# A change to a kernel

A Trainium2 kernel in Tile for eight cores. Each change is traced through the code before it is run; then its result is given, and at the end why.

## The inputs

From the reference program:

~~~python
D_MODEL = 2048
BATCH = 1
SEQ = 256
DEPTH = 1
CHUNK = 64
Q_BLOCK = 128
EPS = 1e-6
DN_HEADS = 8
DN_DK = 128
DN_DV = 128
CONV_K = 4
FOX_HEADS = 8
FOX_DH = 128
DN_QK = DN_HEADS * DN_DK
DN_V = DN_HEADS * DN_DV
FOX_W = FOX_HEADS * FOX_DH
MIX_WIDTH = DN_V + FOX_W
CONV_CH = 2 * DN_QK + DN_V
IN_SIZES = (DN_QK, DN_QK, DN_V, DN_V, DN_HEADS, DN_HEADS, FOX_W, FOX_W, FOX_W, FOX_HEADS)
IN_WIDTH = 2 * DN_QK + 2 * DN_V + 2 * DN_HEADS + 3 * FOX_W + FOX_HEADS
N_GROUPS = 4
EXPERTS_PER_GROUP = 8
TOP_K = 2
D_EXPERT = 512
kernel_name = 'hybrid_deltanet_fox_hmoe_block'
_drawn_inputs = setup_float32
def setup_float32(seed: int = 0) -> dict:
    key = jax.random.key(0)
    ks = jax.random.split(key, 24)
    f32 = jnp.float32
    L, D = DEPTH, D_MODEL
    nrm = lambda k_, shape, fan: jax.random.normal(k_, shape, f32) * (fan ** -0.5)
    dt = jax.random.uniform(ks[8], (L, DN_HEADS), f32, 0.001, 0.1)
    return {
        'x': jax.random.normal(ks[0], (BATCH, SEQ, D), f32),
        'c': jax.random.normal(ks[1], (BATCH, D), f32),
        'w_ada': nrm(ks[2], (L, D, 6 * D), D),
        'b_ada': 0.01 * jax.random.normal(ks[3], (L, 6 * D), f32),
        'norm1_g': 1.0 + 0.01 * jax.random.normal(ks[4], (L, D), f32),
        'w_in': nrm(ks[5], (L, D, IN_WIDTH), D),
        'conv_w': nrm(ks[6], (L, CONV_K, CONV_CH), CONV_K),
        'a_log': jnp.log(jax.random.uniform(ks[7], (L, DN_HEADS), f32, 1.0, 16.0)),
        'dt_bias': dt + jnp.log(-jnp.expm1(-dt)),
        'dn_onorm_g': 1.0 + 0.01 * jax.random.normal(ks[9], (L, DN_DV), f32),
        'fox_f_bias': jax.random.uniform(ks[10], (L, FOX_HEADS), f32, 1.0, 3.0),
        'w_out': nrm(ks[11], (L, MIX_WIDTH, D), MIX_WIDTH),
        'norm2_g': 1.0 + 0.01 * jax.random.normal(ks[12], (L, D), f32),
        'w_router_group': nrm(ks[13], (L, D, N_GROUPS), D),
        'b_router_group': 0.01 * jax.random.normal(ks[14], (L, N_GROUPS), f32),
        'w_router_expert': nrm(ks[15], (L, D, N_GROUPS * EXPERTS_PER_GROUP), D),
        'b_router_expert': 0.01 * jax.random.normal(ks[16], (L, N_GROUPS * EXPERTS_PER_GROUP), f32),
        'w1': nrm(ks[17], (L, N_GROUPS, EXPERTS_PER_GROUP, D, D_EXPERT), D),
        'w3': nrm(ks[18], (L, N_GROUPS, EXPERTS_PER_GROUP, D, D_EXPERT), D),
        'w2': nrm(ks[19], (L, N_GROUPS, EXPERTS_PER_GROUP, D_EXPERT, D), D_EXPERT),
        'final_g': 1.0 + 0.01 * jax.random.normal(ks[20], (D,), f32),
    }
def setup_float32(seed=0):
    import zlib
    import numpy as np
    out = dict(_drawn_inputs(seed))
    spreads = {}
    factors = {'norm1_g': 3.947,
     'dn_onorm_g': 2.68,
     'norm2_g': 3.351,
     'b_router_group': 32.671,
     'b_router_expert': 3.198,
     'final_g': 32.804}
    for name, (base, spread) in spreads.items():
        noise = np.random.default_rng([zlib.crc32(name.encode()), seed]).standard_normal(out[name].shape)
        drawn = base * np.exp(spread * noise) if base else spread * noise
        out[name] = __import__('jax').numpy.asarray(drawn.astype(out[name].dtype))
    for name, factor in factors.items():
        out[name] = (out[name] * factor).astype(out[name].dtype)
    return out
def setup_inputs():
    return {k: jnp.asarray(v).astype(jnp.bfloat16) for k, v in setup_float32(0).items()}
~~~

## The kernel

This version passes the check below. Parts that the changes do not touch are left out, as marked.

~~~python
import numpy as np
import ml_dtypes
import concourse.bass as bass
import concourse.tile as tile
from concourse import mybir
F32 = mybir.dt.float32
BF = mybir.dt.bfloat16
I32 = mybir.dt.int32
AF = mybir.ActivationFunctionType
OP = mybir.AluOpType
AX = mybir.AxisListType
GROUPS = [list(range(8))]
ALL = ("core_a", "core_b", "hbm")
D = 2048
EPS = 1e-6
NEG = -1e30
DEPTH = 2
SHIFT = 0
def input_shard_spec():
    return {
        "w_out": (None, None, ALL),
        "w1": (None, ("core_a", "core_b"), "hbm", None, None),
        "w3": (None, ("core_a", "core_b"), "hbm", None, None),
        "w2": (None, ("core_a", "core_b"), "hbm", None, None),
        "a_log": (None, ALL),
        "dt_bias": (None, ALL),
        "fox_f_bias": (None, ALL),
    }
def _consts():
    p = np.arange(128)[:, None]
    f = np.arange(128)[None, :]
# ... lines 32 to 44 left out
    cb = [ident, neg_strict, neg_incl, low_incl_neg] + lvls + [tri_strict, np.ones((128, 128)), iota1]
    cb = np.concatenate([c.astype(np.float32) for c in cb], axis=1)
# ... lines 47 to 49 left out
    cf = np.concatenate([c.astype(np.float32) for c in [ident, tri_incl, np.ones((128, 128)), sel]], axis=1)
    return cb.astype(ml_dtypes.bfloat16), cf
def kernel(tc, ins, outs):
    nc = tc.nc
    v, s, g, pe, sy = nc.vector, nc.scalar, nc.gpsimd, nc.tensor, nc.sync
    def mm(out, l, r, start=True, stop=True, **kw):
        return pe.matmul(out, lhsT=l, rhs=r, start=start, stop=stop, **kw)
    cbn, cfn = _consts()
    cb_d = nc.inline_tensor(cbn, name="cb_const")
    cf_d = nc.inline_tensor(cfn, name="cf_const")
    x_in = ins["x"]
    pid = sy.partition_id()
# ... lines 62 to 67 left out
    def slot(i, name, n=8192):
        return sp_.tile([128, n], BF, name=name, tag=f"s{i}", bufs=1)
    cb = per.tile([128, cbn.shape[1]], BF, name="cb")
    cf = per.tile([128, cfn.shape[1]], F32, name="cf")
    ident_b = cb[:, 0:128]
# ... lines 73 to 77 left out
    ones_b = cb[:, 1536:1664]
    iota1 = cb[:, 1664:1728]
    ident = cf[:, 0:128]
    tri = cf[:, 128:256]
    ones = cf[:, 256:384]
    sel = cf[0:16, 384:392]
    mh = per.tile([128, 2], F32, name="mh")
    g.memset(mh[:], -0.5)
    MH = lambda ap_: mh[:, 0:ap_.shape[1]]
    att = ExitStack()
    ap = att.enter_context(tc.sbuf_pool(name="ap", bufs=1))
    a2 = att.enter_context(tc.sbuf_pool(name="a2", bufs=1))
    wo = a2.tile([128, 16, 256], BF, name="wo")
    oall = [a2.tile([128, 8, 512], BF, name=f"oall{a}") for a in range(2)]
    chain = []
    def bulk(out, in_, eng=None):
        i = (eng or sy).dma_start(out=out, in_=in_)
        if len(chain) >= DEPTH:
            tc.add_manual_dep(i.ins, chain[-DEPTH].ins.name,
                              mybir.DependencyInfo(mybir.DependencyClass.Sync, mybir.DependencyReason.DATA), reason="queue depth")
        if chain:
            tc.add_manual_dep(i.ins, chain[-1].ins.name,
                              mybir.DependencyInfo(mybir.DependencyClass.NoSync, mybir.DependencyReason.DATA), reason="queue order")
        chain.append(i)
        return i
    def after(i, j):
        tc.add_manual_dep(i.ins, j.ins.name,
                          mybir.DependencyInfo(mybir.DependencyClass.NoSync, mybir.DependencyReason.DATA), reason="order")
    def ldc(name, src, shape, eng=g, dt=BF, pool=per):
        tl = pool.tile(shape, dt, name=name)
        eng.dma_start(out=tl[:], in_=src)
        return tl
    cT = per.tile([128, 16], BF, name="cT")
    sy.dma_start(out=cT[:], in_=ins["c"][0, :].rearrange("(p k) -> p k", k=16))
    bada = per.tile([1, 6, 256], BF, name="bada")
# ... lines 113 to 115 left out
    cw = ap.tile([128, 3, 4], BF, name="cw")
# ... lines 117 to 119 left out
    al = ap.tile([128, 3], BF, name="al")
# ... lines 121 to 123 left out
    xsl = a2.tile([128, 2, 256], BF, name="xsl")
    g.dma_start(out=xsl[:], in_=x_in[0, :, bass.ds(pid_g * 256, 256)].rearrange("(t p) d -> p t d", p=128))
    n2s = per.tile([128, 2], BF, name="n2s")
    g.dma_start(out=n2s[:], in_=ins["norm2_g"][0, bass.ds(pid_g * 256, 256)].rearrange("(k p) -> p k", p=128), allow_slow_non_contiguous=True)
    fgr = per.tile([1, 256], BF, name="fgr")
    g.dma_start(out=fgr[:], in_=ins["final_g"][bass.ds(pid_g * 256, 256)].rearrange("(o n) -> o n", o=1))
    wr = per.tile([128, 2, 36], BF, name="wr")
    g.dma_start(out=wr[:, :, 0:4], in_=ins["w_router_group"][0, bass.ds(pid_g * 256, 256), :].rearrange("(k p) n -> p k n", p=128))
    g.dma_start(out=wr[:, :, 4:36], in_=ins["w_router_expert"][0, bass.ds(pid_g * 256, 256), :].rearrange("(k p) n -> p k n", p=128))
    br = per.tile([1, 36], BF, name="br")
    s.dma_start(out=br[:, 0:4], in_=ins["b_router_group"][:, :])
    s.dma_start(out=br[:, 4:36], in_=ins["b_router_expert"][:, :])
    s.dma_start(out=cb[:], in_=cb_d[:, :])
    s.dma_start(out=cf[:], in_=cf_d[:, :])
    xs_ = slot(6, "xs")
    x_sb = xs_[:, 0:4096].rearrange("p (t d) -> p t d", t=2)
    xT = xs_[:, 4096:8192].rearrange("p (k t) -> p k t", k=16)
    wada = ins["w_ada"][0].rearrange("(p k) n -> p k n", k=16)
    PARTS = (0, 1, 3, 4, 2, 5)
    wa = []
    def load_ada(gi, sl):
        tl = slot(sl, f"wa{gi}")[:].rearrange("p (j k n) -> p j k n", j=2, k=16)
        for j in range(2):
            c0 = PARTS[2 * gi + j]
            bulk(tl[:, j], wada[:, :, bass.ds(pid * 256 + c0 * D, 256)])
        wa.append(tl)
    load_ada(0, 0)
    bulk(x_sb, x_in[0].rearrange("(t p) d -> p t d", p=128))
    load_ada(1, 4)
    winX = slot(1, "winX", 16 * 515)[:].rearrange("p (k n) -> p k n", k=16)
    winY = slot(2, "winY")[:, 0:16 * 384].rearrange("p (k n) -> p k n", k=16)
    wi = ins["w_in"][0].rearrange("(k p) n -> p k n", p=128)
    WC = {}
    for nm, w_, o_, c0 in (("k", winX, 0, 1024), ("vb", winX, 384, 6160), ("q", winX, 128, 0), ("v", winX, 256, 2048),
                           ("qb", winY, 128, 4112), ("kb", winY, 256, 5136), ("z", winY, 0, 3072)):
        WC[nm] = w_[:, :, o_:o_ + 128]
        bulk(WC[nm], wi[:, :, bass.ds(pid * 128 + c0, 128)])
        if nm == "vb":
            for i, c1 in enumerate((4096, 4104, 7184)):
                sy.dma_start(out=winX[:, :, 512 + i:513 + i], in_=wi[:, :, bass.ds(pid + c1, 1)], allow_slow_non_contiguous=True)
    wvg = winX[:, :, 384:515]
    load_ada(2, 5)
    bulk(wo[:], ins["w_out"][0].rearrange("(k p) n -> p k n", p=128))
    W = {}
    def load_w(n, e, tl, dma):
        if n == "w2":
            tv = tl[:].rearrange("p (k n) -> p k n", k=4)
            src = ins[n][0, 0, e].rearrange("(k p) n -> p k n", p=128)
            h = 2
        else:
            tv = tl[:].rearrange("p (k n) -> p k n", k=16)
            src = ins[n][0, 0, e].rearrange("(k p) n -> p k n", p=128)
            h = 8
        for i in range(2):
            dma(tv[:, i * h:(i + 1) * h], src[:, i * h:(i + 1) * h])
        W[n, e] = tv
    wz = per.tile([128, 128], BF, name="wz")
    v.memset(wz[:], 0.0)
    ps = ExitStack()
    pp = ps.enter_context(tc.psum_pool(name="pp", bufs=1))
    def PS(name, shape, tag, bufs=None, dt=F32):
        return pp.tile(shape, dt, name=name, tag=tag, bufs=bufs)
    A = lambda name, shape, dt=F32: PS(name, shape, "A", 3, dt)
    B = lambda name, shape, dt=F32: PS(name, shape, "B", 3, dt)
    C = lambda name, shape, dt=F32: PS(name, shape, "C", 2, dt)
    def warm(n, name, l=None, x=None, pool=None):
        pt = C("warm" + name, [128, 512])
        for _ in range(n):
            mm(pt[:], wz[:, 0:128] if l is None else l, wz[:].unsqueeze(1).to_broadcast([128, 4, 128]) if x is None else x)
    warm(16, "a")
    sc = per.tile([128, 16], F32, name="sc")
    s.activation(sc[:], cT[:], AF.Silu)
    chl = per.tile([128, 16, 2], BF, name="chl")
    v.tensor_copy(chl[:, :, 0], sc[:])
    v.tensor_tensor(chl[:, :, 1], sc[:], chl[:, :, 0], OP.subtract)
    e0 = per.tile([1, 2], BF, name="e0")
    v.memset(e0[:, 0:1], 1.0)
    v.memset(e0[:, 1:2], 0.0)
    def modrows(gi, name):
        pt = A("pm" + name, [2, 2, 256])
        rt = ap.tile([2, 512], F32, name="rows" + name, tag="rows", bufs=2)
        for j in range(2):
            for k in range(16):
                mm(pt[:, j, :], chl[:, k, :], wa[gi][:, j, k, :], start=(k == 0), stop=False, skip_group_check=True)
            mm(pt[:, j, :], e0[:], bada[:, PARTS[2 * gi + j], :], start=False, stop=True, skip_group_check=True)
            v.tensor_copy(rt[:, j * 256:(j + 1) * 256], pt[:, j, :])
        return rt
    def allgather(dst, src, pat):
        with tc.collective(replica_groups=GROUPS, shared_outs=[dst], sems=1) as cc:
            (recv,) = cc.sems
            inc = cc.remote_dma_broadcast_einops(dst, src, remote_sem=recv, repeat=pat)
            cc.wait_inc(recv, inc, acquire=[dst])
    rowsA = modrows(0, "A")
    rall = ap.tile([16, 512], F32, name="rall", tag="rall")
    allgather(rall[:], rowsA[:], "R p c -> S (R p) c")
    pn = B("pn", [128, 2, 16], BF)
    pe.transpose(pn[:, 0, :], n1r[:], ident_b[0:16, 0:16])
    pe.transpose(pn[:, 1, :], n2r[:], ident_b[0:16, 0:16])
    n12 = per.tile([128, 2, 16], F32, name="n12")
    v.tensor_copy(n12[:], pn[:])
    for kq in range(4):
        pt = B(f"xtp{kq}", [128, 4, 256], BF)
        for kk in range(4):
            k = 4 * kq + kk
            for t in range(2):
                pe.transpose(pt[:, kk, t * 128:(t + 1) * 128], x_sb[:, t, k * 128:(k + 1) * 128], ident_b)
        (v.tensor_copy if kq % 2 else s.copy)(xT[:, 4 * kq:4 * kq + 4, :], pt[:])
    ssx = per.tile([128, 2], F32, name="ssx")
    hhl = slot(3, "hhl", 16 * 514)[:].rearrange("p (k n) -> p k n", k=16)
    for t in range(2):
        junk = hhl[:, 8 * t:8 * t + 8, 0:256]
        s.activation(junk, x_sb[:, t, :].rearrange("p (a b) -> p a b", a=8), AF.Square, accum_out=ssx[:, t:t + 1])
    rx = per.tile([128, 2], F32, name="rx")
    v.tensor_scalar(rx[:], ssx[:], 1.0 / D, EPS, OP.mult, OP.add)
    g.tensor_tensor(rx[:], rx[:], MH(rx[:]), OP.pow)
    alf = per.tile([128, 3], F32, name="alf")
    cwf = per.tile([128, 3, 4], F32, name="cwf")
    def rep(col, name, eng, tag=None, bufs=None):
        t_ = ap.tile([128, 128], F32, name=name, tag=tag or name, bufs=bufs or 1)
        eng.tensor_scalar(t_[:], ones, col, None, OP.mult)
        return t_
    def cols(rall_, name):
        pt = A("pc" + name, [128, 4, 8])
        for q in range(4):
            mm(pt[:, q, :], rall_[:, q * 128:(q + 1) * 128], sel)
        return pt[:].rearrange("p (j h) r -> p j r h", h=2)
    k2 = lambda tl: tl.rearrange("p (r h) -> p r h", h=2)
    warm(12, "b")
    pcA = cols(rall, "A")
    s1 = per.tile([128, 16], F32, name="s1")
    i_s1 = v.scalar_tensor_tensor(k2(s1[:]), pcA[:, 1], 1.0, k2(n12[:, 0, :]), OP.add, OP.mult)
    for k in range(16):
        s.activation(hhl[:, k, 0:256], xT[:, k, :], AF.Copy, scale=s1[:, k:k + 1])
        v.scalar_tensor_tensor(hhl[:, k, 256:512], xT[:, k, :], s1[:, k:k + 1], hhl[:, k, 0:256], OP.mult, OP.subtract)
        if k == 0:
            shv = hhl[:, :, 512].rearrange("p (r h) -> p r h", h=2)
            v.tensor_copy(shv, pcA[:, 0])
            v.tensor_tensor(hhl[:, :, 513].rearrange("p (r h) -> p r h", h=2), pcA[:, 0], shv, OP.subtract)
    prr = B("prr", [128, 256])
    for t in range(2):
        mm(prr[:, t * 128:(t + 1) * 128], rep(rx[:, t:t + 1], f"rrx{t}", v, "rp", 3)[:], ident)
    Rr = ap.tile([128, 256], F32, name="Rr")
    v.tensor_copy(Rr[:], prr[:])
    def projT(name, pool):
        pt = pool("pj" + name, [128, 258])
        w = WC[name]
        for k in range(16):
            mm(pt[:], w[:, k], hhl[:, k, 256:514], start=(k == 0), stop=False, skip_group_check=True)
            mm(pt[:, 0:256], w[:, k], hhl[:, k, 0:256], start=False, stop=(k == 15), skip_group_check=True)
        cc_ = ap.tile([128, 1], F32, name="cc" + name)
        v.tensor_reduce(cc_[:], pt[:, 256:258], AX.X, OP.add)
        return pt, cc_
    after(v.tensor_copy(alf[:], al[:]), i_s1)
    after(v.tensor_copy(cwf[:], cw[:]), i_s1)
    qkv = ap.tile([128, 3, 256], F32, name="qkv")
    CI = {"q": 0, "k": 1, "v": 2}
    def conv(nm):
        i = CI[nm]
        pt, cc_ = projT(nm, A)
        pad = ap.tile([128, 259], F32, name=f"pad{i}", tag="pad", bufs=2)
        v.memset(pad[:, 0:3], 0.0)
        v.tensor_tensor(pad[:, 3:259], pt[:, 0:256], Rr[:], OP.mult)
        s.activation(pad[:, 3:259], pad[:, 3:259], AF.Identity, bias=cc_[:])
        y = ap.tile([128, 256], F32, name=f"cy{i}", tag="cy", bufs=2)
        v.tensor_scalar(y[:], pad[:, 0:256], cwf[:, i, 0:1], None, OP.mult)
        for j in range(1, 4):
            v.scalar_tensor_tensor(y[:], pad[:, j:j + 256], cwf[:, i, j:j + 1], y[:], OP.mult, OP.add)
        s.activation(qkv[:, i, :], y[:], AF.Silu)
    conv("k")
    rowsB = modrows(1, "B")
    gates = ap.tile([128, 2, 3], F32, name="gates")
    vb = ap.tile([128, 2, 128], F32, name="vb")
    pvt = [A(f"pjv{t}", [128, 131]) for t in range(2)]
    pcv = C("pcv", [2, 131])
    for k in range(16):
        mm(pcv[:], hhl[:, k, 512:514], wvg[:, k], k == 0, k == 15)
        for t in range(2):
            for hl in range(2):
                mm(pvt[t][:], hhl[:, k, hl * 256 + t * 128:hl * 256 + (t + 1) * 128], wvg[:, k], start=(k == 0 and hl == 0), stop=(k == 15 and hl == 1))
    cvr = ap.tile([2, 131], F32, name="cvr")
    s.copy(cvr[:], pcv[:])
    pcb_ = C("pcbv", [128, 131])
    mm(pcb_[:], ones[0:2, :], cvr[:])
    cvb = ap.tile([128, 131], F32, name="cvb")
# ... lines 308 to 310 left out
    gx = ap.tile([128, 2, 3], F32, name="gx")
# ... lines 312 to 315 left out
    gab = ap.tile([128, 2, 3], F32, name="gab")
# ... lines 317 to 319 left out
    sp = ap.tile([128, 2, 3], F32, name="sp")
    v.scalar_tensor_tensor(sp[:], gx[:], 0.0, gab[:], OP.max, OP.add)
    nea = ap.tile([128, 1], F32, name="nea")
    s.activation(nea[:], alf[:, 0:1], AF.Exp)
    gsp = ap.tile([128, 4], F32, name="gsp")
# ... lines 325 to 328 left out
    ktok = ap.tile([128, 2, 128], F32, name="ktok")
    vtok = ap.tile([128, 2, 128], F32, name="vtok")
    def tokmaj(i, dst):
        pt = B(f"ktp{i}", [128, 2, 128])
        for t in range(2):
            pe.transpose(pt[:, t, :], qkv[:, i, t * 128:(t + 1) * 128], ident)
        s.copy(dst[:], pt[:])
# ... lines 336 to 338 left out
    gcl = ap.tile([128, 2, 4], F32, name="gcl")
    v.tensor_copy(gcl[:], pgc[:])
    gc, glast = gcl[:, 0, 0:2], gcl[:, 1, 0:2]
    fcol = ap.tile([128, 2], F32, name="fcol")
    v.tensor_copy(fcol[:, 0:1], gcl[:, 0, 2:3])
    v.tensor_tensor(fcol[:, 1:2], gcl[:, 0, 3:4], gcl[:, 1, 2:3], OP.add)
    epst = ap.tile([128, 1], F32, name="epst")
    v.memset(epst[:], EPS)
    def lognorm(i, nm):
        sq = ap.tile([128, 256], F32, name="sq" + nm, tag="sq")
        s.activation(sq[:], qkv[:, i, :], AF.Square)
        pss = B("pss" + nm, [128, 2])
        for t in range(2):
            mm(pss[:, t:t + 1], sq[:, t * 128:(t + 1) * 128], ones[:, 0:1])
        ll = ap.tile([128, 2], F32, name="ll" + nm)
        s.activation(ll[:], pss[:], AF.Ln, bias=epst[:])
        v.tensor_scalar(ll[:], ll[:], -0.5, None, OP.mult)
        return ll
    lk = lognorm(1, "k")
    cols_t = ap.tile([128, 5, 2], F32, name="cols_t")
# ... lines 359 to 361 left out
    E = [ap.tile([128, 2, 128], F32, name=f"E{t}") for t in range(2)]
    MQ = [ap.tile([128, 2, 128], F32, name=f"MQ{t}") for t in range(2)]
    def decay(t, h, col, neg, i):
        rr_ = rep(cols_t[:, col, t:t + 1], f"rc{t}{h}", v, "rp", 3)
        pe_ = B(f"pE{t}{h}", [128, 128])
        mm(pe_[:], rr_[:], ident, True, False)
        mm(pe_[:], ident_b, neg, False, True)
        s.activation(E[t][:, h, :], pe_[:], AF.Exp, bias=cols_t[:, 0, t:t + 1])
        pk = B(f"pK{t}{h}", [128, 128])
        ts = slice(t * 128, (t + 1) * 128)
        mm(pk[:], qkv[:, 1, ts], qkv[:, i, ts])
        v.tensor_tensor(MQ[t][:, h, :], pk[:], E[t][:, h, :], OP.mult)
    for t in range(2):
        decay(t, 0, 2, neg_strict, 1)
    T = [None, None]
    U = [None, None]
    X = [None, None]
    def msk_(i, t):
        m_ = ap.tile([128, 128], F32, name=f"Ms{i}{t}", tag=f"Ms{t}", bufs=3)
        (g if i > 1 else v).tensor_tensor(m_[:], MQ[t][:, 0, :], lvl[i], OP.mult)
        return m_
    for t in range(2):
        U[t] = ap.tile([128, 128], F32, name=f"U{t}")
        T[t] = ap.tile([128, 128], F32, name=f"T{t}")
        X[t] = ap.tile([128, 128], F32, name=f"X{t}")
# ... lines 387 to 410 left out
    ecol = ap.tile([128, 4, 2], F32, name="ecol")
# ... lines 412 to 414 left out
    rallB = ap.tile([16, 512], F32, name="rallB", tag="rall")
    allgather(rallB[:], rowsB[:], "R p c -> S (R p) c")
    pz, ccz = projT("z", A)
    zg = ap.tile([128, 256], F32, name="zg")
    v.tensor_tensor(zg[:], pz[:, 0:256], Rr[:], OP.mult)
    s.activation(zg[:], zg[:], AF.Silu, bias=ccz[:])
    dngf = ap.tile([128, 1], F32, name="dngf")
    v.tensor_copy(dngf[:], dng[:])
    v.tensor_scalar(zg[:], zg[:], dngf[:], None, OP.mult)
    vbt = ap.tile([128, 2, 128], F32, name="vbt", tag="vbt")
    for t in range(2):
        v.tensor_scalar(vbt[:, t, :], vtok[:, t, :], ecol[:, 2, t:t + 1], None, OP.mult)
    kd0 = ap.tile([128, 128], F32, name="kd0")
    v.tensor_scalar(kd0[:], ktok[:, 0, :], ecol[:, 0, 0:1], None, OP.mult)
    wk1 = ap.tile([128, 128], F32, name="wk1")
# ... lines 430 to 432 left out
    u0 = ap.tile([128, 128], F32, name="u0")
# ... lines 434 to 436 left out
    w1T = ap.tile([128, 128], F32, name="w1T")
# ... lines 438 to 440 left out
    S1 = ap.tile([128, 128], F32, name="S1")
# ... lines 442 to 445 left out
    vn1 = ap.tile([128, 128], F32, name="vn1")
# ... lines 447 to 449 left out
    oq = ap.tile([128, 128], F32, name="oq")
    v.tensor_scalar(oq[:], pqs[:], ecol[:, 3, 1:2], None, OP.mult)
    po = C("po", [128, 2, 128])
    mm(po[:, 0, :], MQ[0][:, 1, :], u0[:])
    mm(po[:, 1, :], MQ[1][:, 1, :], vn1[:])
    oa = ap.tile([128, 2, 128], F32, name="oa", tag="vbt")
    v.tensor_copy(oa[:, 0, :], po[:, 0, :])
    v.tensor_tensor(oa[:, 1, :], oq[:], po[:, 1, :], OP.add)
    so = ap.tile([128, 2], F32, name="so")
    jo = ap.tile([128, 128], BF, name="jo")
    for t in range(2):
        s.activation(jo[:], oa[:, t, :], AF.Square, accum_out=so[:, t:t + 1])
    ro = ap.tile([128, 2], F32, name="ro")
    v.tensor_scalar(ro[:], so[:], 1.0 / 128, EPS, OP.mult, OP.add)
    g.tensor_tensor(ro[:], ro[:], MH(ro[:]), OP.pow)
    osend = [a2.tile([128, 2, 256], BF, name=f"osend{a}") for a in range(2)]
    of = ap.tile([128, 2, 256], F32, name="of")
    pot = B("pot", [128, 256])
    for t in range(2):
        v.tensor_scalar(oa[:, t, :], oa[:, t, :], ro[:, t:t + 1], None, OP.mult)
        pe.transpose(pot[:, t * 128:(t + 1) * 128], oa[:, t, :], ident)
    v.tensor_tensor(of[:, 0, :], pot[:], zg[:], OP.mult)
    def hilo(a):
        v.tensor_copy(osend[a][:, 0, :], of[:, a, :])
        v.tensor_tensor(osend[a][:, 1, :], of[:, a, :], osend[a][:, 0, :], OP.subtract)
    hilo(0)
    pq, ccq = projT("qb", A)
    qb = ap.tile([128, 256], F32, name="qb")
    v.tensor_tensor(qb[:], pq[:, 0:256], Rr[:], OP.mult)
    v.tensor_scalar(qb[:], qb[:], ccq[:], float(128.0 ** -0.5), OP.add, OP.mult)
    pkb, cck = projT("kb", A)
    kb = ap.tile([128, 256], F32, name="kb")
    v.tensor_tensor(kb[:], pkb[:, 0:256], Rr[:], OP.mult)
    v.tensor_scalar(kb[:], kb[:], cck[:], None, OP.add)
    rf = [rep(fcol[:, t:t + 1], f"rf{t}", v) for t in range(2)]
    rsum = ap.tile([128, 2], F32, name="rsum")
    pf = [None, None]
    for t in range(2):
# ... lines 488 to 494 left out
        nm = ap.tile([128, 1], F32, name=f"nm{t}")
        v.tensor_reduce(nm[:], pl[:], AX.X, OP.max, negate=True)
        pf[t] = ap.tile([128, n], F32, name=f"pf{t}")
# ... lines 498 to 503 left out
    pT = ap.tile([128, 3, 128], F32, name="pT")
    v.tensor_copy(pT[:], ptp[:])
    pob = C("pob", [128, 2, 128])
    mm(pob[:, 0, :], pT[:, 0, :], vb[:, 0, :])
    mm(pob[:, 1, :], pT[:, 1, :], vb[:, 0, :], True, False)
    mm(pob[:, 1, :], pT[:, 2, :], vb[:, 1, :], False, True)
    ob = ap.tile([128, 2, 128], F32, name="ob")
    for t in range(2):
        v.tensor_scalar(ob[:, t, :], pob[:, t, :], rsum[:, t:t + 1], None, OP.mult)
    pobt = B("pobt", [128, 256])
    for t in range(2):
        pe.transpose(pobt[:, t * 128:(t + 1) * 128], ob[:, t, :], ident)
    s.copy(of[:, 1, :], pobt[:])
    hilo(1)
    rowsC = modrows(2, "C")
    pcB = cols(rallB, "B")
    sh2 = per.tile([128, 16], F32, name="sh2")
    s2 = per.tile([128, 16], F32, name="s2")
# ... lines 522 to 524 left out
    for j in range(2):
        for k in range(2):
            mm(pl2[:, j, k:k + 1], rowsB[:, j * 256 + k * 128:j * 256 + (k + 1) * 128], ones[0:2, 0:1])
    sh2s = per.tile([128, 2], F32, name="sh2s")
    s2s = per.tile([128, 2], F32, name="s2s")
# ... lines 530 to 533 left out
    g12 = per.tile([128, 2, 256], F32, name="g12")
# ... lines 535 to 537 left out
    fgb = per.tile([128, 256], F32, name="fgb")
    s.copy(fgb[:], pfg[:])
    wrs = per.tile([128, 2, 36], F32, name="wrs")
    wrf = per.tile([128, 2, 36], F32, name="wrf")
# ... lines 542 to 544 left out
    pay = per.tile([128, 110], F32, name="pay")
# ... lines 546 to 556 left out
    x1 = per.tile([128, 2, 256], F32, name="x1")
    x1s = per.tile([128, 366], F32, name="x1s")
    x1sb = x1s[:].bitcast(BF)
    x1T = a2.tile([128, 2, 256], F32, name="x1T")
    for t in range(2):
        pt = A(f"pmix{t}", [128, 256])
# ... lines 563 to 569 left out
        v.tensor_tensor(x1[:, t, :], x1[:, t, :], xsl[:, t, :], OP.add)
        s.copy(x1sb[:, t * 256:(t + 1) * 256], x1[:, t, :])
        jx = a2.tile([128, 256], BF, name=f"jx{t}", tag="jx")
        s.activation(jx[:], x1[:, t, :], AF.Square, accum_out=pay[:, t * 37 + 36:t * 37 + 37])
        pxt = B(f"pxt{t}", [128, 2, 128])
        for k in range(2):
            pe.transpose(pxt[:, k, :], x1[:, t, k * 128:(k + 1) * 128], ident)
        v.tensor_copy(x1T[:, :, t * 128:(t + 1) * 128], pxt[:])
        pr = B(f"pr{t}", [128, 36])
        for k in range(2):
            mm(pr[:], x1T[:, k, t * 128:(t + 1) * 128], wrs[:, k, :], k == 0, k == 1)
        v.tensor_copy(pay[:, t * 37:t * 37 + 36], pr[:])
    v.tensor_copy(x1s[:, 256:366], pay[:])
    LW = [("w1", 0, 0), ("w3", 0, 6), ("w1", 1, 4), ("w3", 1, 1), ("w1", 2, 2), ("w3", 2, 3), ("w1", 3, 5)]
    for n, e, sl in LW:
        load_w(n, e, slot(sl, f"w_{n}_{e}"), bulk)
    att.close()
    moe = ExitStack()
    w2p = moe.enter_context(tc.sbuf_pool(name="w2p", bufs=1, reuse_waits="tile"))
    m1 = moe.enter_context(tc.sbuf_pool(name="m1", bufs=1, reuse_waits="tile"))
    for n, e in (("w3", 3), ("w2", 0)):
        load_w(n, e, w2p.tile([128, 8192], BF, name=f"w_{n}_{e}"), bulk)
    x1all = m1.tile([128, 8, 366], F32, name="x1all")
    x1allb = x1all[:].bitcast(BF)
    allgather(x1all[:], x1s[:], "R p c -> S p R c")
    warm(12, "c", x1allb[:, 0, 0:128], x1allb[:, 0, 0:512])
    sump = per.tile([128, 110], F32, name="sump")
    payall = x1all[:, :, 256:366]
    v.tensor_reduce(sump[:], payall.rearrange("p r c -> p c r"), AX.X, OP.add)
    pbr = A("pbr", [128, 36])
    mm(pbr[:], ones_b[0:1, :], br[:])
    cst = per.tile([128, 36], F32, name="cst")
    v.tensor_tensor(cst[:], pbr[:], sump[:, 74:110], OP.add)
    r2 = per.tile([128, 2], F32, name="r2")
    lg = per.tile([128, 2, 36], F32, name="lg")
    mask4 = per.tile([128, 2, 4], BF, name="mask4")
    comb4 = per.tile([128, 2, 4], F32, name="comb4")
    for t in range(2):
        v.tensor_scalar(r2[:, t:t + 1], sump[:, t * 37 + 36:t * 37 + 37], 1.0 / D, EPS, OP.mult, OP.add)
        g.tensor_tensor(r2[:, t:t + 1], r2[:, t:t + 1], MH(r2[:, t:t + 1]), OP.pow)
        v.scalar_tensor_tensor(lg[:, t, :], sump[:, t * 37:t * 37 + 36], r2[:, t:t + 1], cst[:], OP.mult, OP.add)
        ng = per.tile([128, 1], F32, name=f"ng{t}")
        v.tensor_reduce(ng[:], lg[:, t, 0:4], AX.X, OP.max, negate=True)
        eg = per.tile([128, 4], F32, name=f"eg{t}")
        sg_ = per.tile([128, 1], F32, name=f"sg{t}")
        s.activation(eg[:], lg[:, t, 0:4], AF.Exp, bias=ng[:], accum_out=sg_[:])
        pen = per.tile([128, 4], F32, name=f"pen{t}")
        v.tensor_scalar(pen[:], lg[:, t, 0:4], ng[:], 0.0, OP.add, OP.is_lt)
        v.tensor_scalar(pen[:], pen[:], NEG, None, OP.mult)
        elm = per.tile([128, 4, 8], F32, name=f"elm{t}")
        v.tensor_tensor(elm[:], lg[:, t, 4:36].rearrange("p (a b) -> p a b", a=4), pen[:].unsqueeze(2).to_broadcast([128, 4, 8]), OP.add)
        mx = per.tile([128, 8], F32, name=f"mx{t}")
        v.max(mx[:], elm[:].rearrange("p a b -> p (a b)"))
        nm1 = per.tile([128, 1], F32, name=f"nm1{t}")
        v.tensor_scalar(nm1[:], mx[:, 0:1], -1.0, None, OP.mult)
        ee = per.tile([128, 32], F32, name=f"ee{t}")
        s.activation(ee[:], elm[:].rearrange("p a b -> p (a b)"), AF.Exp, bias=nm1[:])
        den = per.tile([128, 1], F32, name=f"den{t}")
# ... lines 628 to 630 left out
        msk = per.tile([128, 32], F32, name=f"msk{t}")
        v.tensor_scalar(msk[:], elm[:].rearrange("p a b -> p (a b)"), mx[:, 1:2], None, OP.is_ge)
        v.tensor_scalar(ee[:], ee[:], den[:], None, OP.mult)
        v.tensor_copy(mask4[:, t, :], msk[:, bass.ds(pid_v * 4, 4)])
        v.tensor_copy(comb4[:, t, :], ee[:, bass.ds(pid_v * 4, 4)])
    ppos = A("ppos", [128, 3, 4])
    mm(ppos[:, 0, :], tri_strict_b, mask4[:, 0, :])
    mm(ppos[:, 1, :], ones_b, mask4[:, 0, :], True, False)
    mm(ppos[:, 1, :], tri_strict_b, mask4[:, 1, :], False, True)
    mm(ppos[:, 2, :], ones_b, mask4[:, 0, :], True, False)
    mm(ppos[:, 2, :], ones_b, mask4[:, 1, :], False, True)
    pos1 = per.tile([128, 2, 4], F32, name="pos1")
    v.scalar_tensor_tensor(pos1[:], ppos[:, 0:2, :], 1.0 + SHIFT, mask4[:], OP.add, OP.mult)
    cmax = per.tile([128, 1], F32, name="cmax")
    v.tensor_reduce(cmax[:], ppos[:, 2, :], AX.X, OP.max)
    cnti = per.tile([128, 1], I32, name="cnti")
    v.tensor_scalar(cnti[:], cmax[:], float(SHIFT), None, OP.add)
    x1n_lhs = lambda t, k: x1allb[:, k // 2, t * 256 + (k % 2) * 128:t * 256 + (k % 2) * 128 + 128]
    ps.close()
    def gather(pool, posb, b, GB=4):
        Sg = m1.tile([128, 2, 4, 64], BF, name=f"Sg{b}", tag="Sg")
        for t in range(2):
            for e in range(4):
                v.tensor_scalar(Sg[:, t, e, :], iota1, posb[:, t, e:e + 1], r2[:, t:t + 1], OP.is_equal, OP.mult)
        hT = m1.tile([128, 16, 256], BF, name=f"hT{b}", tag="hT")
        for k in range(16):
            pt = pool.tile([128, 256], F32, name=f"pgt{b}_{k}", tag="gt", bufs=GB)
            for t in range(2):
                mm(pt[:], x1n_lhs(t, k), Sg[:, t].rearrange("p e s -> p (e s)"), t == 0, t == 1)
            if k % 2 == 0:
                v.tensor_scalar(hT[:, k], pt[:], s2[:, k:k + 1], sh2[:, k:k + 1], OP.mult, OP.add)
            else:
                s.activation(hT[:, k], pt[:], AF.Identity, bias=sh2[:, k:k + 1], scale=s2[:, k:k + 1])
        return hT
    def up(pool, hT, e, hid, b, UB=2):
        pgt = {}
        for n in ("w1", "w3"):
            pgt[n] = pool.tile([128, 4, 64], F32, name=f"p{n}{e}_{b}", tag="u" + n, bufs=UB)
            for ft in range(4):
                for k in range(16):
                    mm(pgt[n][:, ft, :], W[n, e][:, k, ft * 128:(ft + 1) * 128], hT[:, k, e * 64:(e + 1) * 64], k == 0, k == 15)
        us = m1.tile([128, 4, 64], BF, name=f"us{e}_{b}", tag="us", bufs=2)
        s.activation(us[:], pgt["w1"][:], AF.Silu)
        v.tensor_tensor(hid[:, e], pgt["w3"][:], us[:], OP.mult)
    def swt(pool, posb, b, GB=4):
        Sw = m1.tile([128, 2, 4, 64], BF, name=f"Sw{b}", tag="Sw")
        SwT = m1.tile([128, 2, 256], BF, name=f"SwT{b}", tag="SwT")
        for t in range(2):
            for e in range(4):
                v.tensor_scalar(Sw[:, t, e, :], iota1, posb[:, t, e:e + 1], comb4[:, t, e:e + 1], OP.is_equal, OP.mult)
        for pr_ in range(2):
            for t in range(2):
                ptt = pool.tile([128, 128], BF, name=f"pswt{b}_{pr_}{t}", tag="gt", bufs=GB)
                pe.transpose(ptt[:], Sw[:, t, 2 * pr_:2 * pr_ + 2, :].rearrange("p a b -> p (a b)"), ident_b)
                v.tensor_copy(SwT[:, pr_, t * 128:(t + 1) * 128], ptt[:])
        return SwT
    def down(pool, hid, y_sb, pr_, b, YB=2):
        py = pool.tile([128, 4, 512], F32, name=f"py{b}_{pr_}", tag="y", bufs=YB)
        for ft in range(4):
            for hf in range(2):
                e = 2 * pr_ + hf
                for cbk in range(4):
                    mm(py[64 * hf:64 * hf + 64, cbk, :], hid[:, e, ft, :], W["w2", e][:, ft, cbk * 512:(cbk + 1) * 512], ft == 0, ft == 3)
        for cbk in range(4):
            (v.tensor_copy if cbk % 2 else s.copy)(y_sb[:, pr_, cbk * 512:(cbk + 1) * 512], py[:, cbk, :])
    def combine(pool, SwT, y_sb, ypart, b, YB=2):
        for t in range(2):
            pc = pool.tile([128, 4, 512], F32, name=f"pcmb{b}_{t}", tag="y", bufs=YB)
            for cbk in range(4):
                for pr_ in range(2):
                    mm(pc[:, cbk, :], SwT[:, pr_, t * 128:(t + 1) * 128], y_sb[:, pr_, cbk * 512:(cbk + 1) * 512], pr_ == 0, pr_ == 1)
            for cbk in range(4):
                dst = ypart[:, t, cbk * 512:(cbk + 1) * 512]
                if b:
                    v.tensor_tensor(dst, pc[:, cbk, :], dst, OP.add)
                else:
                    (v.tensor_copy if cbk % 2 else s.copy)(dst, pc[:, cbk, :])
    hid = m1.tile([128, 4, 4, 64], BF, name="hid")
    with tc.psum_pool(name="pm", bufs=1) as pm:
        hT = gather(pm, pos1, 0)
        SwT = swt(pm, pos1, 0)
        for e in range(4):
            up(pm, hT, e, hid, 0)
    load_w("w2", 1, slot(0, "w_w2_1"), bulk)
    load_w("w2", 2, slot(6, "w_w2_2"), bulk)
    load_w("w2", 3, slot(4, "w_w2_3"), bulk)
    yy = slot(5, "yy")
    y_sb = yy[:, 0:4096].rearrange("p (a d) -> p a d", a=2)
    ypart = yy[:, 4096:8192].rearrange("p (t d) -> p t d", t=2)
    with tc.psum_pool(name="pd", bufs=1) as pd:
        for pr_ in range(2):
            down(pd, hid, y_sb, pr_, 0)
        combine(pd, SwT, y_sb, ypart, 0)
    nmax = nc.values_load(cnti[0:1, 0:1], min_val=0, max_val=256 + SHIFT)
    with tc.If(nmax > 64):
        with tc.psum_pool(name="po", bufs=1) as po_:
            for b in range(1, 4):
                posb = m1.tile([128, 2, 4], F32, name=f"posb{b}", tag="posb")
                v.tensor_scalar(posb[:], pos1[:], -64.0 * b, None, OP.add)
                hTb = gather(po_, posb, b, 2)
                SwTb = swt(po_, posb, b, 2)
                hidb = m1.tile([128, 4, 4, 64], BF, name=f"hid{b}", tag="hid")
                for e in range(4):
                    load_w("w1", e, slot(0, f"ow1_{b}{e}"), sy.dma_start)
                    load_w("w3", e, slot(2, f"ow3_{b}{e}"), sy.dma_start)
                    up(po_, hTb, e, hidb, b, 1)
                for pr_ in range(2):
                    load_w("w2", 2 * pr_, slot(6, f"ow2_{b}{pr_}0"), sy.dma_start)
                    load_w("w2", 2 * pr_ + 1, slot(4, f"ow2_{b}{pr_}1"), sy.dma_start)
                    down(po_, hidb, y_sb, pr_, b, 1)
                combine(po_, SwTb, y_sb, ypart, b, 1)
    ff = slot(1, "ff")
    yred = m1.tile([128, 2, 256], BF, name="yred")
    x2 = m1.tile([128, 2, 256], F32, name="x2")
    fs = [m1.tile([128, 130], F32, name=f"fs{t}") for t in range(2)]
    fall = [ff[:, 2080 * t:2080 * t + 2080].bitcast(F32).rearrange("p (r c) -> p r c", r=8) for t in range(2)]
    fallb = [ff[:, 2080 * t:2080 * t + 2080].rearrange("p (r c) -> p r c", r=8) for t in range(2)]
    ssf = m1.tile([128, 2], F32, name="ssf")
    for t in range(2):
        v.memset(fs[t][:, 128:130], 0.0)
    with tc.collective(replica_groups=GROUPS, shared_outs=[yred[:], fall[0], fall[1]], shared_ins=[ypart], sems=4) as cc:
        incs = [cc.remote_dma_broadcast_einops(yred[:, t, :], ypart[:, t, :], remote_sem=cc.sems[t], reduce="R p (S c) -> S p c", op=OP.add)
                for t in range(2)]
        for t in range(2):
            cc.wait_inc(cc.sems[t], incs[t], acquire=[yred[:, t, :]], acquire_for_writing=[ypart[:, t, :]])
            v.tensor_tensor(x2[:, t, :], yred[:, t, :], g12[:, 1, :], OP.mult)
            v.tensor_tensor(x2[:, t, :], x2[:, t, :], x1[:, t, :], OP.add)
            jx = m1.tile([128, 256], BF, name=f"jy{t}", tag="jy")
# ... lines 759 to 770 left out
        sy.dma_start(out=outs[0][0, t * 128:(t + 1) * 128, :], in_=ot.rearrange("p r c -> p (r c)"))
# ... lines 772 to 774 left out
~~~

## The check

Each version is built for the chip and then run in the instruction-level simulator with its race detector on. The run must end, and the outputs must be finite and agree with the reference within bounds. A version can fail by a data race, a semaphore race, a deadlock, NaN or inf, wrong values, a read of memory that it has not written, or a refusal by the build. The simulator fills memory that was never written with NaN and refuses most reads of bytes that still belong to an earlier tile. Tile gives a tile its slot at its first write; tiles of one tag take their slots in the order in which the code first writes them, while other ready work may be reordered; a deadlock over slots is found when the kernel is built. The race detector takes semaphore waits and drains, with what follows from them, as order. Queue order serves between TensorE's matmuls and transposes, except in the row-tile case below; on another engine it does not order a compute instruction's write after an earlier compute instruction's read, whatever the distance. It also counts as data races, when nothing orders them, two engines on one PSUM bank and 32-partition quadrant, reads included; two matmuls from different row tiles of one tiling mode into one bank and quadrant; and two Pool instructions in which different Q7 cores both read or both write the same 16 partitions, the cores being counted from each operand's start partition. A wait on an engine's compute instruction covers its earlier compute instructions. Most reads of SBUF or PSUM bytes last written under another tensor's name are refused, padding included.

## Change 1, to the kernel above

~~~diff
--- before.py
+++ after.py
@@ -90,8 +90,12 @@
     wo = a2.tile([128, 16, 256], BF, name="wo")
     oall = [a2.tile([128, 8, 512], BF, name=f"oall{a}") for a in range(2)]
     chain = []
+    hold = []
     def bulk(out, in_, eng=None):
         i = (eng or sy).dma_start(out=out, in_=in_)
+        while hold:
+            tc.add_manual_dep(i.ins, hold.pop().ins.name,
+                              mybir.DependencyInfo(mybir.DependencyClass.Sync, mybir.DependencyReason.DATA), reason="after exchange")
         if len(chain) >= DEPTH:
             tc.add_manual_dep(i.ins, chain[-DEPTH].ins.name,
                               mybir.DependencyInfo(mybir.DependencyClass.Sync, mybir.DependencyReason.DATA), reason="queue depth")
@@ -133,8 +137,6 @@
     br = per.tile([1, 36], BF, name="br")
     s.dma_start(out=br[:, 0:4], in_=ins["b_router_group"][:, :])
     s.dma_start(out=br[:, 4:36], in_=ins["b_router_expert"][:, :])
-    s.dma_start(out=cb[:], in_=cb_d[:, :])
-    s.dma_start(out=cf[:], in_=cf_d[:, :])
     xs_ = slot(6, "xs")
     x_sb = xs_[:, 0:4096].rearrange("p (t d) -> p t d", t=2)
     xT = xs_[:, 4096:8192].rearrange("p (k t) -> p k t", k=16)
@@ -148,22 +150,9 @@
             bulk(tl[:, j], wada[:, :, bass.ds(pid * 256 + c0 * D, 256)])
         wa.append(tl)
     load_ada(0, 0)
+    bulk(cb[:], cb_d[:, :])
     bulk(x_sb, x_in[0].rearrange("(t p) d -> p t d", p=128))
-    load_ada(1, 4)
-    winX = slot(1, "winX", 16 * 515)[:].rearrange("p (k n) -> p k n", k=16)
-    winY = slot(2, "winY")[:, 0:16 * 384].rearrange("p (k n) -> p k n", k=16)
-    wi = ins["w_in"][0].rearrange("(k p) n -> p k n", p=128)
-    WC = {}
-    for nm, w_, o_, c0 in (("k", winX, 0, 1024), ("vb", winX, 384, 6160), ("q", winX, 128, 0), ("v", winX, 256, 2048),
-                           ("qb", winY, 128, 4112), ("kb", winY, 256, 5136), ("z", winY, 0, 3072)):
-        WC[nm] = w_[:, :, o_:o_ + 128]
-        bulk(WC[nm], wi[:, :, bass.ds(pid * 128 + c0, 128)])
-        if nm == "vb":
-            for i, c1 in enumerate((4096, 4104, 7184)):
-                sy.dma_start(out=winX[:, :, 512 + i:513 + i], in_=wi[:, :, bass.ds(pid + c1, 1)], allow_slow_non_contiguous=True)
-    wvg = winX[:, :, 384:515]
-    load_ada(2, 5)
-    bulk(wo[:], ins["w_out"][0].rearrange("(k p) n -> p k n", p=128))
+    bulk(cf[:], cf_d[:, :])
     W = {}
     def load_w(n, e, tl, dma):
         if n == "w2":
@@ -186,10 +175,12 @@
     A = lambda name, shape, dt=F32: PS(name, shape, "A", 3, dt)
     B = lambda name, shape, dt=F32: PS(name, shape, "B", 3, dt)
     C = lambda name, shape, dt=F32: PS(name, shape, "C", 2, dt)
-    def warm(n, name, l=None, x=None, pool=None):
+    def warm(n, name, l=None, x=None, aft=None):
         pt = C("warm" + name, [128, 512])
         for _ in range(n):
-            mm(pt[:], wz[:, 0:128] if l is None else l, wz[:].unsqueeze(1).to_broadcast([128, 4, 128]) if x is None else x)
+            i = mm(pt[:], wz[:, 0:128] if l is None else l, wz[:].unsqueeze(1).to_broadcast([128, 4, 128]) if x is None else x)
+            if aft is not None:
+                after(i, aft)
     warm(16, "a")
     sc = per.tile([128, 16], F32, name="sc")
     s.activation(sc[:], cT[:], AF.Silu)
@@ -199,6 +190,7 @@
     e0 = per.tile([1, 2], BF, name="e0")
     v.memset(e0[:, 0:1], 1.0)
     v.memset(e0[:, 1:2], 0.0)
+    i_rows = [None]
     def modrows(gi, name):
         pt = A("pm" + name, [2, 2, 256])
         rt = ap.tile([2, 512], F32, name="rows" + name, tag="rows", bufs=2)
@@ -206,7 +198,7 @@
             for k in range(16):
                 mm(pt[:, j, :], chl[:, k, :], wa[gi][:, j, k, :], start=(k == 0), stop=False, skip_group_check=True)
             mm(pt[:, j, :], e0[:], bada[:, PARTS[2 * gi + j], :], start=False, stop=True, skip_group_check=True)
-            v.tensor_copy(rt[:, j * 256:(j + 1) * 256], pt[:, j, :])
+            i_rows[0] = v.tensor_copy(rt[:, j * 256:(j + 1) * 256], pt[:, j, :])
         return rt
     def allgather(dst, src, pat):
         with tc.collective(replica_groups=GROUPS, shared_outs=[dst], sems=1) as cc:
@@ -214,6 +206,22 @@
             inc = cc.remote_dma_broadcast_einops(dst, src, remote_sem=recv, repeat=pat)
             cc.wait_inc(recv, inc, acquire=[dst])
     rowsA = modrows(0, "A")
+    hold.append(i_rows[0])
+    load_ada(1, 4)
+    winX = slot(1, "winX", 16 * 515)[:].rearrange("p (k n) -> p k n", k=16)
+    winY = slot(2, "winY")[:, 0:16 * 384].rearrange("p (k n) -> p k n", k=16)
+    wi = ins["w_in"][0].rearrange("(k p) n -> p k n", p=128)
+    WC = {}
+    for nm, w_, o_, c0 in (("k", winX, 0, 1024), ("vb", winX, 384, 6160), ("q", winX, 128, 0), ("v", winX, 256, 2048),
+                           ("qb", winY, 128, 4112), ("kb", winY, 256, 5136), ("z", winY, 0, 3072)):
+        WC[nm] = w_[:, :, o_:o_ + 128]
+        bulk(WC[nm], wi[:, :, bass.ds(pid * 128 + c0, 128)])
+        if nm == "vb":
+            for i, c1 in enumerate((4096, 4104, 7184)):
+                sy.dma_start(out=winX[:, :, 512 + i:513 + i], in_=wi[:, :, bass.ds(pid + c1, 1)], allow_slow_non_contiguous=True)
+    wvg = winX[:, :, 384:515]
+    load_ada(2, 5)
+    bulk(wo[:], ins["w_out"][0].rearrange("(k p) n -> p k n", p=128))
     rall = ap.tile([16, 512], F32, name="rall", tag="rall")
     allgather(rall[:], rowsA[:], "R p c -> S (R p) c")
     pn = B("pn", [128, 2, 16], BF)
@@ -226,7 +234,7 @@
         for kk in range(4):
             k = 4 * kq + kk
             for t in range(2):
-                pe.transpose(pt[:, kk, t * 128:(t + 1) * 128], x_sb[:, t, k * 128:(k + 1) * 128], ident_b)
+                i_tr = pe.transpose(pt[:, kk, t * 128:(t + 1) * 128], x_sb[:, t, k * 128:(k + 1) * 128], ident_b)
         (v.tensor_copy if kq % 2 else s.copy)(xT[:, 4 * kq:4 * kq + 4, :], pt[:])
     ssx = per.tile([128, 2], F32, name="ssx")
     hhl = slot(3, "hhl", 16 * 514)[:].rearrange("p (k n) -> p k n", k=16)
@@ -248,7 +256,7 @@
             mm(pt[:, q, :], rall_[:, q * 128:(q + 1) * 128], sel)
         return pt[:].rearrange("p (j h) r -> p j r h", h=2)
     k2 = lambda tl: tl.rearrange("p (r h) -> p r h", h=2)
-    warm(12, "b")
+    warm(12, "b", aft=i_tr)
     pcA = cols(rall, "A")
     s1 = per.tile([128, 16], F32, name="s1")
     i_s1 = v.scalar_tensor_tensor(k2(s1[:]), pcA[:, 1], 1.0, k2(n12[:, 0, :]), OP.add, OP.mult)
@@ -289,8 +297,8 @@
         for j in range(1, 4):
             v.scalar_tensor_tensor(y[:], pad[:, j:j + 256], cwf[:, i, j:j + 1], y[:], OP.mult, OP.add)
         s.activation(qkv[:, i, :], y[:], AF.Silu)
+    rowsB = modrows(1, "B")
     conv("k")
-    rowsB = modrows(1, "B")
     gates = ap.tile([128, 2, 3], F32, name="gates")
     vb = ap.tile([128, 2, 128], F32, name="vb")
     pvt = [A(f"pjv{t}", [128, 131]) for t in range(2)]
@@ -471,7 +479,7 @@
     v.tensor_tensor(of[:, 0, :], pot[:], zg[:], OP.mult)
     def hilo(a):
         v.tensor_copy(osend[a][:, 0, :], of[:, a, :])
-        v.tensor_tensor(osend[a][:, 1, :], of[:, a, :], osend[a][:, 0, :], OP.subtract)
+        return v.tensor_tensor(osend[a][:, 1, :], of[:, a, :], osend[a][:, 0, :], OP.subtract)
     hilo(0)
     pq, ccq = projT("qb", A)
     qb = ap.tile([128, 256], F32, name="qb")
@@ -514,7 +522,7 @@
     for t in range(2):
         pe.transpose(pobt[:, t * 128:(t + 1) * 128], ob[:, t, :], ident)
     s.copy(of[:, 1, :], pobt[:])
-    hilo(1)
+    i_o1 = hilo(1)
     rowsC = modrows(2, "C")
     pcB = cols(rallB, "B")
     sh2 = per.tile([128, 16], F32, name="sh2")
@@ -580,22 +588,26 @@
             mm(pr[:], x1T[:, k, t * 128:(t + 1) * 128], wrs[:, k, :], k == 0, k == 1)
         v.tensor_copy(pay[:, t * 37:t * 37 + 36], pr[:])
     v.tensor_copy(x1s[:, 256:366], pay[:])
-    LW = [("w1", 0, 0), ("w3", 0, 6), ("w1", 1, 4), ("w3", 1, 1), ("w1", 2, 2), ("w3", 2, 3), ("w1", 3, 5)]
+    LW = [("w1", 0, 0), ("w3", 0, 6), ("w1", 1, 4), ("w3", 1, 1), ("w1", 2, 2), ("w3", 2, 3)]
     for n, e, sl in LW:
+        if (n, e) == ("w3", 2):
+            hold.append(i_o1)
         load_w(n, e, slot(sl, f"w_{n}_{e}"), bulk)
     att.close()
     moe = ExitStack()
     w2p = moe.enter_context(tc.sbuf_pool(name="w2p", bufs=1, reuse_waits="tile"))
     m1 = moe.enter_context(tc.sbuf_pool(name="m1", bufs=1, reuse_waits="tile"))
-    for n, e in (("w3", 3), ("w2", 0)):
-        load_w(n, e, w2p.tile([128, 8192], BF, name=f"w_{n}_{e}"), bulk)
     x1all = m1.tile([128, 8, 366], F32, name="x1all")
     x1allb = x1all[:].bitcast(BF)
     allgather(x1all[:], x1s[:], "R p c -> S p R c")
     warm(12, "c", x1allb[:, 0, 0:128], x1allb[:, 0, 0:512])
     sump = per.tile([128, 110], F32, name="sump")
     payall = x1all[:, :, 256:366]
-    v.tensor_reduce(sump[:], payall.rearrange("p r c -> p c r"), AX.X, OP.add)
+    i_sump = v.tensor_reduce(sump[:], payall.rearrange("p r c -> p c r"), AX.X, OP.add)
+    hold.append(i_sump)
+    load_w("w1", 3, slot(5, "w_w1_3"), bulk)
+    for n, e in (("w3", 3), ("w2", 0)):
+        load_w(n, e, w2p.tile([128, 8192], BF, name=f"w_{n}_{e}"), bulk)
     pbr = A("pbr", [128, 36])
     mm(pbr[:], ones_b[0:1, :], br[:])
     cst = per.tile([128, 36], F32, name="cst")
@@ -638,7 +650,8 @@
     mm(ppos[:, 1, :], ones_b, mask4[:, 0, :], True, False)
     mm(ppos[:, 1, :], tri_strict_b, mask4[:, 1, :], False, True)
     mm(ppos[:, 2, :], ones_b, mask4[:, 0, :], True, False)
-    mm(ppos[:, 2, :], ones_b, mask4[:, 1, :], False, True)
+    i_pp = mm(ppos[:, 2, :], ones_b, mask4[:, 1, :], False, True)
+    warm(6, "d", x1allb[:, 0, 0:128], x1allb[:, 0, 0:512], aft=i_pp)
     pos1 = per.tile([128, 2, 4], F32, name="pos1")
     v.scalar_tensor_tensor(pos1[:], ppos[:, 0:2, :], 1.0 + SHIFT, mask4[:], OP.add, OP.mult)
     cmax = per.tile([128, 1], F32, name="cmax")
@@ -693,18 +706,17 @@
                     mm(py[64 * hf:64 * hf + 64, cbk, :], hid[:, e, ft, :], W["w2", e][:, ft, cbk * 512:(cbk + 1) * 512], ft == 0, ft == 3)
         for cbk in range(4):
             (v.tensor_copy if cbk % 2 else s.copy)(y_sb[:, pr_, cbk * 512:(cbk + 1) * 512], py[:, cbk, :])
-    def combine(pool, SwT, y_sb, ypart, b, YB=2):
+    ypx = m1.tile([128, 2, D], BF, name="ypx")
+    g.memset(ypx[:], 0.0)
+    def combine(pool, SwT, y_sb, b, YB=2):
         for t in range(2):
             pc = pool.tile([128, 4, 512], F32, name=f"pcmb{b}_{t}", tag="y", bufs=YB)
             for cbk in range(4):
                 for pr_ in range(2):
                     mm(pc[:, cbk, :], SwT[:, pr_, t * 128:(t + 1) * 128], y_sb[:, pr_, cbk * 512:(cbk + 1) * 512], pr_ == 0, pr_ == 1)
             for cbk in range(4):
-                dst = ypart[:, t, cbk * 512:(cbk + 1) * 512]
-                if b:
-                    v.tensor_tensor(dst, pc[:, cbk, :], dst, OP.add)
-                else:
-                    (v.tensor_copy if cbk % 2 else s.copy)(dst, pc[:, cbk, :])
+                dst = ypx[:, t, cbk * 512:(cbk + 1) * 512]
+                v.tensor_tensor(dst, pc[:, cbk, :], dst, OP.add)
     hid = m1.tile([128, 4, 4, 64], BF, name="hid")
     with tc.psum_pool(name="pm", bufs=1) as pm:
         hT = gather(pm, pos1, 0)
@@ -714,13 +726,8 @@
     load_w("w2", 1, slot(0, "w_w2_1"), bulk)
     load_w("w2", 2, slot(6, "w_w2_2"), bulk)
     load_w("w2", 3, slot(4, "w_w2_3"), bulk)
-    yy = slot(5, "yy")
-    y_sb = yy[:, 0:4096].rearrange("p (a d) -> p a d", a=2)
-    ypart = yy[:, 4096:8192].rearrange("p (t d) -> p t d", t=2)
-    with tc.psum_pool(name="pd", bufs=1) as pd:
-        for pr_ in range(2):
-            down(pd, hid, y_sb, pr_, 0)
-        combine(pd, SwT, y_sb, ypart, 0)
+    y_sb = slot(5, "yy")[:, 0:4096].rearrange("p (a d) -> p a d", a=2)
+    W0 = dict(W)
     nmax = nc.values_load(cnti[0:1, 0:1], min_val=0, max_val=256 + SHIFT)
     with tc.If(nmax > 64):
         with tc.psum_pool(name="po", bufs=1) as po_:
@@ -729,16 +736,22 @@
                 v.tensor_scalar(posb[:], pos1[:], -64.0 * b, None, OP.add)
                 hTb = gather(po_, posb, b, 2)
                 SwTb = swt(po_, posb, b, 2)
-                hidb = m1.tile([128, 4, 4, 64], BF, name=f"hid{b}", tag="hid")
+                hidb = m1.tile([128, 4, 4, 64], BF, name=f"hid{b}", tag="hidb")
                 for e in range(4):
-                    load_w("w1", e, slot(0, f"ow1_{b}{e}"), sy.dma_start)
+                    load_w("w1", e, slot(1, f"ow1_{b}{e}"), sy.dma_start)
                     load_w("w3", e, slot(2, f"ow3_{b}{e}"), sy.dma_start)
                     up(po_, hTb, e, hidb, b, 1)
                 for pr_ in range(2):
-                    load_w("w2", 2 * pr_, slot(6, f"ow2_{b}{pr_}0"), sy.dma_start)
-                    load_w("w2", 2 * pr_ + 1, slot(4, f"ow2_{b}{pr_}1"), sy.dma_start)
+                    load_w("w2", 2 * pr_, slot(1, f"ow2_{b}{pr_}0"), sy.dma_start)
+                    load_w("w2", 2 * pr_ + 1, slot(2, f"ow2_{b}{pr_}1"), sy.dma_start)
                     down(po_, hidb, y_sb, pr_, b, 1)
-                combine(po_, SwTb, y_sb, ypart, b, 1)
+                combine(po_, SwTb, y_sb, b, 1)
+    W.update(W0)
+    with tc.psum_pool(name="pd", bufs=1) as pd:
+        for pr_ in range(2):
+            down(pd, hid, y_sb, pr_, 0)
+        combine(pd, SwT, y_sb, 0)
+    ypart = ypx[:]
     ff = slot(1, "ff")
     yred = m1.tile([128, 2, 256], BF, name="yred")
     x2 = m1.tile([128, 2, 256], F32, name="x2")
~~~

### Trace

1. The diff, hunk by hunk.
 - `bulk` gains `hold`: a list of instructions whose entries become Sync dependencies of the next bulk DMA.
 - The `cb` and `cf` loads leave the `s` queue and become bulk loads around `x_sb`.
 - `load_ada(1, 4)`, `winX`, `winY`, `load_ada(2, 5)` and `wo` move behind `modrows(0, "A")`, with `hold.append(i_rows[0])` ahead of them.
 - `warm` takes `aft`; `i_rows` and `i_tr` record instructions.
 - `modrows(1, "B")` moves ahead of `conv("k")`.
 - `hilo` returns its last instruction, and `i_o1` holds back `w3` of expert 2.
 - `w1` of expert 3 (slot s5), `w3` of expert 3 and `w2` of expert 0 now load after `i_sump`.
 - `warm(6, "d", ...)` is added on PSUM tag C.
 - `ypx` `[128, 2, 2048]` BF is new in `m1`, cleared by Pool; `combine` always adds into it.
 - `y_sb` alone remains in slot s5. The first pass's `down` and `combine` move behind the `If`.
 - Inside the `If`, weights use slots s1 and s2, and `hidb` gets tag `"hidb"`. `W0` saves and restores `W`.

2. Constants. `bulk(cb[:], cb_d[:, :])` and `bulk(cf[:], cf_d[:, :])` write the same tiles under the same names. The first printed PE read of `ident_b` is the transpose into `pn`, after both loads in code order. Tile draws that read-after-write edge, so these moves add no unwritten read.

3. First hold: can the load wait on something that needs it? `i_rows[0]` is the copy of `pt[:, 1, :]` for rowsA. Its matmuls read `chl`, `wa[0]`, `e0` and `bada`. `wa[0]` comes from `load_ada(0, 0)`, ahead in `chain`. The next bulk, `load_ada(1, 4)` for j = 0, pops the entry and waits for that copy. Nothing in the copy's ancestry comes from slot s4, so there is no circle.

4. Order of `modrows(1, "B")` and `conv("k")`. Tag A has 3 buffers and is now first written as pmA, pcA, pmB, pjk, then the two pjv tiles. pmB is released after its copies, pjk after its reduction and product. Tag `rows` has 2: rowsA, rowsB, rowsC; rowsC takes rowsA's slot after its allgather. `wa[1]` precedes the `k` columns in the chain. The swap only changes which of two independent results comes first.

5. Second hold. In `LW`, at `("w3", 2)`, `hold.append(i_o1)` makes the first half of that load wait for `hilo(1)`. Slot s3 held `hhl`, last read by `projT("kb", A)`, which precedes `hilo(1)`. `hilo(1)` reads `of`, which stems from `vb`, `qb` and `kb`; none needs w3 of expert 2. The `wo` load that follows `hilo(1)` in use is earlier in the chain. Closed.

6. Third hold. `w1` of expert 3 waits for `i_sump`, which needs `x1all` from the exchange, which needs `x1s`. The exchange uses none of the three late weights. Slot s5's former tile `wa2` was last read by `modrows(2, "C")`. `W["w1", 3]` is set before `up(..., 3, ...)` reads it.

7. `warm` with `aft`. The 12 matmuls of "b" follow `i_tr`, an earlier PE instruction; the 6 of "d" follow `i_pp`, also earlier. Both operands of "d" are slices of `x1allb`, columns 0 to 511 of BF, written by the exchange as x1 halves. The tile "warmd" takes a C buffer before `ps.close()`. It is never read, which harms nothing, as with "c".

8. `ypx`. `g.memset(ypx[:], 0.0)` writes SBUF, legal for Pool, and every later `v.tensor_tensor(dst, pc[:, cbk, :], dst, OP.add)` has one PSUM input and one SBUF input. The Trainium skill's PSUM page allows at most one PSUM tensor input to a VectorE instruction, which holds here. Starting from zero gives the same sum as the former copy, up to rounding.

9. Space. Growth in `m1` is `ypx` 8192 bytes plus `hidb` 2048.
 - The slots hold 5 × 16384 + 16480 + 16448 = 114848.
 - `w2p` holds 32768.
 - Printed `m1` tiles: x1all 11712, Sg 1024, hT 8192, us 1024, Sw 1024, SwT 1024, hid 2048, hidb 2048, posb 32, ypx 8192, yred 1024, x2 2048, fs 1088, ssf 32, jy 512, giving 41024.
 - Printed `per` tiles come to about 19840.
 - The total is about 208480 against about 212992 (208 KiB). Some tiles sit in left-out lines, so this total is not complete; about 4400 bytes remain for them. The sum shows no overflow.

10. Weights across the `If`. After it, `W.update(W0)` restores w2 of experts 0 to 3 in w2p, s0, s6 and s4. Inside, only s1 and s2 are rewritten; their earlier tiles (w3 of expert 1, w1 of expert 2) were last read by the first four `up` calls. So `down(pd, hid, y_sb, pr_, 0)` reads intact weights.

11. Which tiles now live across the `If`? The moved block reads `hid`, `SwT`, `ypx` and the w2 tiles. For `hid` the tag inside was changed to `"hidb"`, so `hid` may stay. For `SwT` the line is `SwT = m1.tile([128, 2, 256], BF, name=f"SwT{b}", tag="SwT")`, in a pool with `bufs=1` and no override. The call `SwT = swt(pm, pos1, 0)` writes SwT0 before the `If`, and `combine(pd, SwT, y_sb, 0)` reads it after the `If`.

12. Trip b = 1 inside the `If`: `SwTb = swt(po_, posb, b, 2)` first writes SwT1 by `v.tensor_copy(SwT[:, pr_, ...], ptt[:])`, tag `"SwT"`. The one slot is held by SwT0, whose release depends on all its accessors, among them the four-block matmuls of `combine(pd, ...)` for t = 0 and 1. So SwT1 waits for an instruction placed after the `If`.

13. Could that `combine` be scheduled ahead of the `If`? The `If` is scheduled as one unit, so nothing inside can wait while outside work is interleaved. The outer `combine` also needs `y_sb` from the outer `down`, which rewrites bytes the inner `down` and `combine` use, and adds into `ypx` after the inner adds. Both order it behind the `If`. So SwT1 needs the release of SwT0, that needs the outer `combine`, and that needs the `If` which contains SwT1. In the old code the outer `combine` stood ahead of the `If`, so the slot was free.

14. Does it matter whether `nmax > 64` is ever true? No: slots are given when the kernel is built, and the body of the `If` is traced in any case. `Sg`, `Sw` and `hT` have the same one-slot form, but their b = 0 readers (`gather`, `swt`, `up`) all precede the `If`, so they release.

15. Remaining place: `yy` in s5 is now first written inside the `If` and again outside. Its predecessor, w1 of expert 3, is read only by the first `up` pass, so it adds no second circle.

16. Weighing: the holds, the constants and `ypx` stand. The single slot of tag `"SwT"`, held across the `If` by SwT0 and demanded inside it by SwT1, is a cycle on every schedule and is met at the build, ahead of any simulated fault. The forecast is a deadlock over slots.

Verdict before the run: it deadlocks (chance of passing: 4 in 100).

### Result

The version deadlocked.

~~~text
concourse.bass_interp.DeadlockException: Deadlock detected!
Tile SwT1_2150 (needed by I-2069, BassTileConditionalBlock from kernel.py::732) is waiting for a slot of tag 'SwT' of pool 'm1' (bufs=1); all of that tag's slots are held by SwT0_1491.
If the tiles on a line above must be live at the same time, raise bufs= for their tag or give some of them another tag.
Core 0, ins I-4375, BassTilePoolBoundary (alloc boundary of pool pd) from kernel.py::750 deadlocked waiting for instruction I-4374, BassTilePoolBoundary (release boundary of pool po) from kernel.py::733 to complete in instruction I-4375
Core 0, ins I-4379, InstMatmult from kernel.py::56 deadlocked waiting for instruction I-4375, BassTilePoolBoundary (alloc boundary of pool pd) from kernel.py::750 to complete in instruction I-4379
Core 0, ins I-4379, InstMatmult from kernel.py::56 deadlocked waiting for instruction I-4362, InstMatmult from kernel.py::56 to start in instruction I-4379
Core 0, ins I-4379, InstMatmult from kernel.py::56 deadlocked waiting for instruction I-4130, InstMatmult from kernel.py::56 to start in instruction I-4379
Core 0, ins I-4379, InstMatmult from kernel.py::56 deadlocked waiting for instruction I-3703, InstMatmult from kernel.py::697 to start in instruction I-4379
Core 0, ins I-4380, InstMatmult from kernel.py::56 deadlocked waiting for instruction I-4375, BassTilePoolBoundary (alloc boundary of pool pd) from kernel.py::750 to complete in instruction I-4380
~~~

## Why change 1 failed

Another version passed the same check. Against the failing version:

~~~diff
--- before.py
+++ after.py
@@ -687,7 +687,7 @@
         v.tensor_tensor(hid[:, e], pgt["w3"][:], us[:], OP.mult)
     def swt(pool, posb, b, GB=4):
         Sw = m1.tile([128, 2, 4, 64], BF, name=f"Sw{b}", tag="Sw")
-        SwT = m1.tile([128, 2, 256], BF, name=f"SwT{b}", tag="SwT")
+        SwT = m1.tile([128, 2, 256], BF, name=f"SwT{b}", tag=f"SwT{min(b, 1)}")
         for t in range(2):
             for e in range(4):
                 v.tensor_scalar(Sw[:, t, e, :], iota1, posb[:, t, e:e + 1], comb4[:, t, e:e + 1], OP.is_equal, OP.mult)
~~~

`swt` creates its result with `tag="SwT"` in `m1`, a pool with `bufs=1`. The call before the `If` fills that single slot with SwT0. Change 1 moved `combine(pd, SwT, y_sb, 0)` behind the `If`, so SwT0 keeps a reader there and is not released.

Inside the `If`, `SwTb = swt(po_, posb, b, 2)` must write SwT1 for b = 1 into the same slot. Tile schedules an `If` as one unit, so the block cannot start before SwT1 has a slot. The outer `combine` cannot run first: its PSUM pool `pd` waits for the release of `po` inside the block (I-4375 waiting for I-4374), and its inputs are ordered after the block too. The message names the pair: SwT1_2150, needed by I-2069, waits while SwT0_1491 holds all slots of the tag.

The rule is one slot per tag at `bufs=1`, held until the last accessor, with the `If` indivisible. It comes from Tile's rules and is confirmed by the message. In the first kernel the same tag was safe because `combine(pd, SwT, y_sb, ypart, 0)` stood before the `If`.

The repair, `tag=f"SwT{min(b, 1)}"`, gives b = 0 its own slot, while b = 1 to 3 share another whose readers lie inside the block. It cures the cycle.

On a chip. The build stops while the instructions are being ordered, so no program exists and nothing reaches a chip.

The trace in hindsight. The forecast was right. Steps 11 to 13 decided it: SwT0 is read after the `If`, SwT1 wants its slot inside, and the block is indivisible. The message confirms that pair. The `pd`/`po` pool boundary is a further tie that step 13 did not use.

Step 10 is false in "only s1 and s2 are rewritten": the inner `down(po_, hidb, y_sb, pr_, b, 1)` also writes slot s5 through `y_sb`, as step 15 says. It harms nothing, since `w1` of expert 3 is read before.

Step 9 left space open because of left-out lines. The passing version adds another 1024-byte tile, so space sufficed; it also clears the holds and `ypx` in the simulator.

To carry over. When a reader is moved behind a Tile `If`, list each tile it keeps alive across the block and check that, at `bufs=1`, no tile of the same tag is first written inside; renaming the tag of one such tile, as with `hidb`, does not cover the others.
